# A change to a kernel

A Trainium2 kernel in raw Bass. Each change is traced through the code before it is run; then its result is given, and at the end why.

## The inputs

From the reference program:

~~~python
D_MODEL = 1024
BATCH = 1
SEQ = 512
DEPTH = 2
DEC_BATCH = 8
DEC_SEQ = 8
PAST_LEN = 4096
PAGE_SIZE = 128
CONV_WIDTH = 512
CONV_K = 3
RET_HEADS = 4
RET_DK = 128
RET_DV = 256
RET_QK_WIDTH = RET_HEADS * RET_DK
RET_V_WIDTH = RET_HEADS * RET_DV
RET_CHUNK = 128
MEM_LEN = 256
MEM_HEADS = 4
MEM_HEAD_DIM = 128
MEM_WIDTH = MEM_HEADS * MEM_HEAD_DIM
N_BRANCH = 3
D_FF = 4 * D_MODEL
ROPE_BASE = 10000.0
LN_EPS = 1e-5
GN_EPS = 1e-6
DEEPNORM_ALPHA = (2 * DEPTH) ** 0.25
DEEPNORM_BETA = (8 * DEPTH) ** -0.25
SPLITS = (CONV_WIDTH, CONV_WIDTH, CONV_WIDTH, RET_QK_WIDTH, RET_QK_WIDTH,
          RET_V_WIDTH, RET_V_WIDTH, MEM_WIDTH, N_BRANCH * D_MODEL)
IN_WIDTH = sum(SPLITS)
kernel_name = "hybrid_conv_retention_memory_deepnorm_step"
_drawn_inputs = setup_inputs
def setup_inputs(seed: int = 0) -> dict:
    key = jax.random.key(seed)
    ks = jax.random.split(key, 24)
    f32 = jnp.float32
    nrm = lambda k, shape, scale: jax.random.normal(k, shape, f32) * scale
    return {
        "x_prompt": nrm(ks[0], (BATCH, SEQ, D_MODEL), 1.0),
        "x_sample": nrm(ks[1], (DEC_BATCH, DEC_SEQ, D_MODEL), 1.0),
        "cache_mem_k": nrm(ks[2], (DEPTH, DEC_BATCH, MEM_LEN, MEM_HEADS, MEM_HEAD_DIM), 1.0),
        "cache_mem_v": nrm(ks[3], (DEPTH, DEC_BATCH, MEM_LEN, MEM_HEADS, MEM_HEAD_DIM), 1.0),
        "state_conv": nrm(ks[4], (DEPTH, DEC_BATCH, CONV_K - 1, CONV_WIDTH), 1.0),
        "state_ret": nrm(ks[5], (DEPTH, DEC_BATCH, RET_HEADS, RET_DK, RET_DV), RET_DK ** -0.5),
        "mem_prompt": nrm(ks[6], (BATCH, MEM_LEN, D_MODEL), 1.0),
        "w_in": nrm(ks[7], (DEPTH, D_MODEL, IN_WIDTH), D_MODEL ** -0.5),
        "b_gate": nrm(ks[8], (DEPTH, N_BRANCH * D_MODEL), 0.02),
        "conv_w": nrm(ks[9], (DEPTH, CONV_K, CONV_WIDTH), CONV_K ** -0.5),
        "ret_gn_g": 1.0 + nrm(ks[10], (DEPTH, RET_V_WIDTH), 0.02),
        "w_conv_out": nrm(ks[11], (DEPTH, CONV_WIDTH, D_MODEL), CONV_WIDTH ** -0.5),
        "w_ret_out": nrm(ks[12], (DEPTH, RET_V_WIDTH, D_MODEL), RET_V_WIDTH ** -0.5),
        "w_mem_out": nrm(ks[13], (DEPTH, MEM_WIDTH, D_MODEL), MEM_WIDTH ** -0.5),
        "w_out": nrm(ks[14], (DEPTH, D_MODEL, D_MODEL), DEEPNORM_BETA * D_MODEL ** -0.5),
        "w_mem_kv": nrm(ks[15], (DEPTH, D_MODEL, 2 * MEM_WIDTH), D_MODEL ** -0.5),
        "ln1_g": 1.0 + nrm(ks[16], (DEPTH, D_MODEL), 0.02),
        "ln1_b": nrm(ks[17], (DEPTH, D_MODEL), 0.02),
        "w_up": nrm(ks[18], (DEPTH, D_MODEL, D_FF), D_MODEL ** -0.5),
        "w_down": nrm(ks[19], (DEPTH, D_FF, D_MODEL), DEEPNORM_BETA * D_FF ** -0.5),
        "ln2_g": 1.0 + nrm(ks[20], (DEPTH, D_MODEL), 0.02),
        "ln2_b": nrm(ks[21], (DEPTH, D_MODEL), 0.02),
    }
def setup_inputs(seed=0):
    import zlib
    import numpy as np
    out = dict(_drawn_inputs(seed))
    spreads = {}
    factors = {'b_gate': 8.0, 'ret_gn_g': 8.0}
    for name, (base, spread) in spreads.items():
        noise = np.random.default_rng([zlib.crc32(name.encode()), seed]).standard_normal(out[name].shape)
        drawn = base * np.exp(spread * noise) if base else spread * noise
        out[name] = __import__('jax').numpy.asarray(drawn.astype(out[name].dtype))
    for name, factor in factors.items():
        out[name] = (out[name] * factor).astype(out[name].dtype)
    return out
~~~

## The kernel

This version passes the check below. Parts that the changes do not touch are left out, as marked.

~~~python
import numpy as np
import concourse.bass as bass
from concourse import mybir
F32 = mybir.dt.float32
F32R = mybir.dt.float32r
ALU = mybir.AluOpType
ACT = mybir.ActivationFunctionType
AX = mybir.AxisListType
DEPTH = 2
D = 1024
SEQ, NB, TS = 512, 8, 8
NS = NB * TS
N = NS + SEQ
HALF = N // 2
P = 128
KT = D // P
CW, H, DK, DV, ML = 512, 4, 128, 256, 256
CHUNK = 128
NCH = SEQ // CHUNK
ALPHA = (2 * DEPTH) ** 0.25
LN_EPS, GN_EPS = 1e-5, 1e-6
ATT_SCALE = P ** -0.5
RET_SCALE = DK ** -0.5
LOG_G = [float(np.log1p(-np.exp2(-5.0 - h))) for h in range(H)]
G_CHUNK = [float(np.exp(CHUNK * g)) for g in LOG_G]
G_TS = [float(np.exp(TS * g)) for g in LOG_G]
PAD = NB * (TS + 2) + SEQ + 2
C_CB, C_CC, C_CH, C_RQ, C_MQ, C_GATE = 0, 512, 1024, 1536, 4608, 5120
T_RQK, T_RV, T_RG, T_RO, T_KV, T_MQ, T_CC, T_CH, T_CB = 0, 8, 16, 24, 40, 48, 52, 56, 60
T_AM, T_WO, T_FF, TILES = 64, 96, 104, 168
STATE_RING = 6
GRP = NB // 2
GT = GRP * TS
KV_RING = 5
SHIFT_TILES = 2
LAST_BY_POOL = 3
RING = 4
PIECE = KT * P
K_COS = 0
K_SIN = K_COS + N
K_DMP = K_SIN + N
K_DMS = K_DMP + H * P
K_QDP = K_DMS + H * NS
K_QDS = K_QDP + H * P
K_KDP = K_QDS + H * NS
K_KDS = K_KDP + H
K_ID = K_KDS + H * GRP
K_MEAN = K_ID + P
K_ALL = K_MEAN + P
V_BG, V_GN, V_CONV, V_LG1, V_LB1, V_LG2, V_LB2 = 0, 24, 32, 44, 52, 60, 68
V_ALL = 76
SIDE = [[], [], [], []]
# ... lines 53 to 71 left out
def use(l, bank, tag):
    return l * len(SIDE[bank]) + SIDE[bank].index(tag) + 1
def layers(nc, xT, memT, kT_cache, v_cache, conv_state, ret_state, w_in, w_conv_out, w_ret_out,
# ... lines 75 to 77 left out
    def place(name, shape, dt, offset=None):
        size = 4 * int(np.prod(shape[1:]))
        if offset is None:
            offset, at[0] = at[0], at[0] + (size + 31) // 32 * 32
        return nc.alloc_sbuf_tensor_at(name, shape, dt, offset=offset)
    def here():
        return at[0]
    stage = place("stage", [P, 2, KT, 2 * P], F32)
    w_hi = place("w_hi", [P, RING, PIECE], F32R)
    w_lo = place("w_lo", [P, RING, PIECE], F32R)
    x_hi = place("x_hi", [P, KT, N], F32R)
    x_lo = place("x_lo", [P, KT, N], F32R)
    a_bhi = here()
    b_hi = place("b_hi", [P, KT, N], F32R)
    a_blo = here()
    b_lo = place("b_lo", [P, KT, N], F32R)
# ... lines 94 to 104 left out
    S = place("S", [P, H, DV], F32, a_r + 8192)
    on = place("on", [P, H, DV], F32, a_r + 12288)
    prod = place("prod", [P, 512], F32, a_r + 16384)
    a_g = here()
# ... lines 109 to 114 left out
    def c_at(name, shape, dt, first):
        return place(name, shape, dt, a_c + 4 * first)
# ... lines 117 to 142 left out
    relu = c_at("relu", [P, 2, N], F32, 0)
    relu4 = c_at("relu4", [P, 4, HALF], F32, 0)
    y = c_at("y", [P, KT, N], F32, 2 * N)
    shift = c_at("shift", [P, N], F32, 9728)
    racc, dacc, sqacc, var = (place(n, [P, N], F32, a_g + 4 * N * i)
                              for i, n in enumerate(("racc", "dacc", "sqacc", "var")))
    sq = place("sq", [P, 2, N], F32, a_g + 20 * N)
# ... lines 150 to 167 left out
    per_d = table_sb[:, K_MEAN:K_MEAN + P]
    def const3(first, a, b, p=P):
        return table_sb[0:p, first:first + a * b].rearrange("p (a b) -> p a b", a=a)
    def vcol(i):
        return vec[:, i:i + 1]
# ... lines 173 to 179 left out
    gp = nc.alloc_psum_tensor("gp", [P, 4, 512], F32)
    qb = nc.alloc_psum_tensor("qb", [P, 4, 512], F32)
    def pair(par):
        return gp[:, 2 * par:2 * par + 2, 0:HALF]
    COLS = (slice(0, HALF), slice(HALF, N))
    def halves(ap):
        return ap.rearrange("p (a b) -> p a b", a=2)
    sem = nc.alloc_semaphore
    split_done = sem("split_done")
    tile_done = sem("tile_done")
    pair_free = [sem(f"pair_free{i}") for i in range(2)]
    stage_full = [sem(f"stage_full{i}") for i in range(2)]
    hi_done = sem("hi_done")
# ... lines 193 to 195 left out
    dve_step = sem("dve_step")
# ... lines 197 to 211 left out
    relu_a, hidden_a = sem("relu_a"), sem("hidden_a")
# ... lines 213 to 241 left out
    r_ready, lb1_in = sem("r_ready"), sem("lb1_in")
    y_ready = [sem(f"y_ready{h}") for h in range(2)]
    relu_in = sem("relu_in")
    hid_ready = sem("hid_ready")
    km_out, st_out, tail_out, y_out = sem("km_out"), sem("st_out"), sem("tail_out"), sem("y_out")
    def filled(eng, l, bank, tag):
        eng.wait_ge(side_full[bank], use(l, bank, tag))
    def drained(eng, l, bank, tag):
        eng.wait_ge(side_free[bank], use(l, bank, tag) + 1)
    def tile_is_done(eng, l, t):
        eng.wait_ge(tile_done, l * TILES + t + 1 + RING)
    block_cm = nc.Block()
    block = block_cm.__enter__()
    @block.sync
    def _(sp):
        def load(l, t, half, src):
            sp.wait_ge(split_done, l * TILES + t + 2)
            rows = src.shape[0] * src.shape[1] // P
            sp.dma_start(stage[:, half, 0:rows, :], src.rearrange("l (k p) c -> p (l k) c", p=P)).then_inc(stage_full[half], 16)
        def four(l, t, w, col, rows=slice(0, D)):
            for i in range(2):
                load(l, t + 2 * i, i, w[bass.ds(l, 1), rows, bass.ds(col + i * 2 * P, 2 * P)])
        def x_pair(h, p):
            rows = slice(2 * p * P, (2 * p + 2) * P)
            return dict(out=r[:, 2 * p:2 * p + 2, COLS[h]], in_=xT[rows, COLS[h]].rearrange("(k p) c -> p k c", p=P))
        for q in range(KT):
            rows = slice(q % 4 * 2 * P, (q % 4 + 1) * 2 * P)
            src = w_in[0:1, rows, C_RQ + q // 4 * 2 * P:C_RQ + (q // 4 + 1) * 2 * P]
            sp.dma_start(stage[:, q // 4, q % 4 * 2:q % 4 * 2 + 2, :],
                         src.rearrange("l (k p) c -> p (l k) c", p=P)).then_inc(first_in[q], 16)
        for p in range(KT // 2):
            sp.dma_start(**x_pair(1, p)).then_inc(x_in[1][p], 16)
        sp.dma_start(table_sb[:, 0:K_DMP], table[:, 0:K_DMP]).then_inc(rope_in, 16)
        four(0, 4 + T_RQK, w_in, 512 + C_RQ)
        sp.dma_start(table_sb[:, K_DMP:K_ALL], table[:, K_DMP:K_ALL]).then_inc(table_in, 16)
        for l in range(DEPTH):
            for j in range(2 if l == 0 else 0, 6):
                four(l, j * 4 + T_RQK, w_in, j * 512 + C_RQ)
            for j in range(2):
                four(l, j * 8 + T_RO, w_in, j * 512 + C_GATE + D)
                four(l, j * 8 + T_RO + 4, w_ret_out, j * 512)
            for j in range(2):
                four(l, j * 4 + T_KV, w_mem_kv, j * 512)
            four(l, T_MQ, w_in, C_MQ)
            four(l, T_CC, w_in, C_CC)
            for j in range(2):
                four(l, j * 4 + T_CH, w_in, j * (C_CB - C_CH) + C_CH)
            for br, w in ((0, w_conv_out), (1, w_mem_out)):
                for j in range(4):
                    load(l, j * 4 + T_AM + 16 * br, 0,
                         w_in[bass.ds(l, 1), :, bass.ds(j * 2 * P + C_GATE + 2 * D * br, 2 * P)])
                    load(l, j * 4 + T_AM + 16 * br + 2, 1, w[bass.ds(l, 1), :, bass.ds(j * 2 * P, 2 * P)])
            for j in range(2):
                four(l, j * 4 + T_WO, w_out, j * 512)
            for g in range(4):
                for j in range(2):
                    four(l, g * 16 + j * 4 + T_FF, w_up, g * D + j * 512)
                for j in range(2):
                    four(l, g * 16 + j * 4 + T_FF + 8, w_down, j * 512, bass.ds(g * D, D))
        for h in range(2):
            for k in range(KT):
                sp.wait_ge(y_ready[h], k + 1)
                sp.dma_start(yT[k * P:(k + 1) * P, COLS[h]], y[:, k, COLS[h]]).then_inc(y_out, 16)
        sp.wait_ge(y_out, 32 * KT)
        sp.wait_ge(km_out, 32 * DEPTH)
        sp.wait_ge(st_out, 16 * DEPTH)
        sp.wait_ge(tail_out, 16 * DEPTH)
        for i in range(STATE_RING):
            sp.wait_ge(s_out_done[i], 16 * state_loads(i) * DEPTH)
    @block.gpsimd
    def _(pool):
        pool.sem_inc(split_done, RING)
        def split_four(l, first, rows=(KT, KT), high_made=False):
            n = l * TILES + first
            for s in range(RING):
                pool.wait_ge(tile_done, n + s + 1)
                if s % 2 == 0 and not high_made:
                    pool.wait_ge(stage_full[s // 2], l * (TILES * 4) + first * 4 + 16)
                pool.sem_inc(split_begun, 1)
                nk = rows[s // 2]
                raw = stage[:, s // 2, 0:nk, (s % 2) * P:(s % 2 + 1) * P]
                hi, lo = (w[:, s, 0:nk * P].rearrange("p (k c) -> p k c", k=nk) for w in (w_hi, w_lo))
                if not high_made:
                    nc.gpsimd.tensor_scalar(hi, raw, 1.0, 1.0, ALU.mult, ALU.mult).then_inc(hi_done, 1)
                pool.wait_ge(hi_done, n + s + 1)
                for k in range(0, nk, 2):
                    ins = nc.gpsimd.tensor_tensor(lo[:, k:k + 2, :], raw[:, k:k + 2, :],
                                                  hi[:, k:k + 2, :].bitcast(F32), ALU.subtract)
                ins.then_inc(split_done, 1)
        def layer(l, last):
            with pool.Fori(0, T_KV // RING - 1) as it:
                split_four(l, it * RING + RING)
            with pool.Fori(0, 2) as it:
                split_four(l, it * RING + T_KV, high_made=True)
            with pool.Fori(0, (T_AM - T_MQ) // RING) as it:
                split_four(l, it * RING + T_MQ)
            with pool.Fori(0, (T_WO - T_AM) // RING) as it:
                split_four(l, it * RING + T_AM, rows=(KT, KT // 2))
            with pool.Fori(0, (TILES - T_WO) // RING + 1 - last) as it:
                split_four(l, it * RING + T_WO)
        for q in range(KT):
            pool.wait_ge(first_hi, q + 1)
            for k in (q % 4 * 2, q % 4 * 2 + 1):
                hi, lo = (w[:, q // 4 * 2:q // 4 * 2 + 2, k * P:(k + 1) * P] for w in (w_hi, w_lo))
                ins = nc.gpsimd.tensor_tensor(lo, stage[:, q // 4, k, :].rearrange("p (s c) -> p s c", s=2),
                                              hi.bitcast(F32), ALU.subtract)
            ins.then_inc(first_split, 1)
            if q % 4 == 3:
                pool.wait_ge(first_split, q + 1)
                pool.sem_inc(stage_full[q // 4], 16)
                pool.sem_inc(hi_done, 2)
                pool.sem_inc(split_done, 2)
        with pool.Fori(0, DEPTH - 1) as l:
            layer(l, False)
        layer(DEPTH - 1, True)
        pool.wait_ge(last_mean_in, 1)
        for k in range(LAST_BY_POOL, KT):
            nc.gpsimd.tensor_tensor(r[:, k, COLS[1]], r[:, k, COLS[1]], racc[:, COLS[1]],
                                    ALU.subtract).then_inc(last_centred, 1)
    @block.tensor
    def _(pe):
        mm = nc.tensor.matmul
        pe.sem_inc(tile_done, RING)
        def product(l, t, half_t, i, hi, lo, nk=KT, wait_k=None, within=None):
            pe.wait_ge(split_done, l * TILES + t + 1 + RING)
            pe.wait_ge(pair_free[i % 2], l * (TILES // 2) + half_t + 1)
            n, last = 0, None
            for k in range(nk):
                if wait_k is not None:
                    wait_k(k)
                for w, x in ((w_hi, hi), (w_hi, lo), (w_lo, hi)):
                    for half in range(2):
                        last = mm(gp[:, 2 * (i % 2) + half, 0:HALF], w[:, i % 4, k * P:(k + 1) * P],
                                  x(k, half), start=(n == 0), stop=(n == 3 * nk - 1))
                    n += 1
                if within is not None and k == nk // 2 - 1:
                    within()
            last.then_inc(tile_done, 1)
        def half_product(l, t, part):
            i = t % 2
            if part == 0:
                pe.wait_ge(split_done, l * TILES + t + 1 + RING)
                pe.wait_ge(pair_free[i], l * (TILES // 2) + t // 2 + 1)
            for k in range(part * KT // 2, (part + 1) * KT // 2):
# ... lines 386 to 401 left out
        def four_a(l, t, ks_between):
            if l == 0 and t == T_RQK:
                for two in range(2):
                    pe.wait_ge(pair_free[two], 1)
                    for k in range(KT):
                        pe.wait_ge(first_split, 4 * two + k // 2 + 1)
                        pe.wait_ge(x_ready[0], k + 1)
                        for j in (2 * two, 2 * two + 1):
                            last = half_rows(j, 0, *X, [k])
                            if k == KT - 1:
                                last.then_inc(half_done, 1)
                return
            for j in range(2):
                may_start_a(l, t, j)
            for k in range(KT):
                pe.wait_ge(x_ready[0], x_count(l, t) + k + 1)
                for j in range(2):
                    last = half_rows(j, 0, *X, [k])
                    if k == KT - 1:
                        last.then_inc(half_done, 1)
                if k == KT // 2 - 1:
                    ks_between()
            for j in (2, 3):
                may_start_a(l, t, j)
                half_rows(j, 0, *X, range(KT)).then_inc(half_done, 1)
        def four_b(l, t, bank_free):
            for j in range(2):
                pe.wait_ge(bank_free, l * 4 + j + 1)
            for k in range(KT):
                pe.wait_ge(x_ready[1], x_count(l, t) + k + 1)
                for j in range(2):
                    last = half_rows(j, 1, *X, [k])
                    if k == KT - 1:
                        last.then_inc(tile_done, 1)
            for j in (2, 3):
                pe.wait_ge(bank_free, l * 4 + j + 1)
                half_rows(j, 1, *X, range(KT)).then_inc(tile_done, 1)
        def x_count(l, t):
            return l * 16 + (8 if t >= T_FF else 0)
        def closing_four(l, t, x, hi, lo):
            for j in range(4):
                may_start_a(l, t, j)
                half_rows(j, 0, hi, lo, range(KT)).then_inc(half_done, 1)
            for j in range(4):
                pe.wait_ge(added_a, l * 8 + 4 * x + j + 1)
                last = half_rows(j, 1, hi, lo, range(KT // 2))
                if j == 0:
                    norm_stats(l, x, 0)
                last = half_rows(j, 1, hi, lo, range(KT // 2, KT))
                last.then_inc(tile_done, 1)
        def tiles_of(buf, first=None):
# ... lines 453 to 457 left out
        X = (tiles_of(x_hi), tiles_of(x_lo))
        B = (tiles_of(b_hi), tiles_of(b_lo))
        M = (tiles_of(m_hi), tiles_of(m_lo))
        def take(l, bank, tag):
            pe.wait_ge(side_free[bank], use(l, bank, tag))
        def f32(out, lhsT, rhs, start=True, stop=True, shared=False):
            return mm(out, lhsT, rhs, start=start, stop=stop, **({"skip_group_check": True} if shared else {}))
        def average(bank, rows, start=True, stop=True):
# ... lines 466 to 468 left out
        def norm_shift(l, x):
            pe.wait_ge(shift_sum, l * 2 + x + 1)
            for h in range(2):
                take(l, h, ("shift", x))
                average(h, racc[:, COLS[h]])
        def norm_stats(l, x, h):
            n, cols = l * 2 + x, COLS[h]
            pe.wait_ge(half_sum[h], n + 1)
            take(l, h, ("mean", x))
            average(h, dacc[:, cols], stop=False)
            pe.wait_ge(half_sq_added[h], n * 3 + 3)
            take(l, 2 + h, ("sq", x))
            average(2 + h, sqacc[:, cols], stop=False)
            if h == 0:
                pe.wait_ge(added_a, n * 4 + 4)
            else:
                pe.wait_ge(pair_free[1], l * (TILES // 2) + (T_FF, TILES)[x] // 2 + 1)
            average(h, r[:, KT - 1, cols], start=False)
            pe.wait_ge(half_sq[h], n * 4 + 4)
            average(2 + h, sq[:, (KT - 1) % 2, cols], start=False)
        def transpose(out, in_, p=P):
            return nc.tensor.transpose(out, in_, ident[0:p, 0:p])
        def flip(out, in_, p=P):
            return f32(out, in_, ident[0:p, 0:p])
        for l in range(DEPTH):
# ... lines 494 to 523 left out
            def swish(i, part):
                half_product(l, T_RG + i, part)
            def ret_gate(i, part):
                half_product(l, T_RO + i, part)
# ... lines 528 to 570 left out
            def sample_out(h, g):
                return qb[h * GT:(h + 1) * GT, 2, g * DV:(g + 1) * DV]
# ... lines 573 to 697 left out
            Z = (tiles_of(b_hi, 0), tiles_of(b_lo, 0))
            Y = (tiles_of(b_hi, 4), tiles_of(b_lo, 4))
# ... lines 700 to 812 left out
            for i in range(4):
                product(l, T_WO + i, (T_WO + i) // 2, i, *M,
                        wait_k=(lambda k: pe.wait_ge(m_ready, l * 8 + k + 1)) if i == 0 else None,
                        within=(lambda: norm_shift(l, 0)) if i == SHIFT_TILES else None)
            closing_four(l, T_WO + 4, 0, *M)
            def mlp(g, first=False, last=False):
                if first:
                    four_a(l, T_FF, ks_between=lambda: norm_stats(l, 0, 1))
                    four_b(l, T_FF, relu_a)
                for i in range(4 * first, 8):
                    product(l, g * 16 + T_FF + i, g * 8 + (T_FF + i) // 2, i, *X)
                for i in range(4 if last else 8):
                    product(l, g * 16 + T_FF + 8 + i, g * 8 + (T_FF + 8 + i) // 2, i, *B,
                            wait_k=(lambda k: pe.wait_ge(hid_ready, l * 32 + g * 8 + k + 1 + 2)) if i == 0 else None,
                            within=(lambda: norm_shift(l, 1)) if last and i == SHIFT_TILES else None)
                if last:
                    closing_four(l, TILES - 4, 1, *B)
            mlp(0, first=True)
            with pe.Fori(1, 3) as g:
                mlp(g)
            mlp(3, last=True)
            if l == DEPTH - 1:
                norm_stats(l, 1, 1)
    @block.scalar
    def _(act):
        act_fn = nc.scalar.activation
        for p in range(KT // 2):
            rows = slice(2 * p * P, (2 * p + 2) * P)
            act.dma_start(r[:, 2 * p:2 * p + 2, COLS[0]],
                          xT[rows, COLS[0]].rearrange("(k p) c -> p k c", p=P)).then_inc(x_in[0][p], 16)
        for q in range(KT):
            act.wait_ge(first_in[q], 16)
            hi = w_hi[:, q // 4 * 2:q // 4 * 2 + 2, q % 4 * 2 * P:(q % 4 + 1) * 2 * P]
            act_fn(hi.rearrange("p s (k c) -> p k s c", k=2),
                   stage[:, q // 4, q % 4 * 2:q % 4 * 2 + 2, :].rearrange("p k (s c) -> p k s c", s=2),
                   ACT.Copy).then_inc(first_hi, 1)
        def free_pair(ins, i):
            ins.then_inc(pair_free[i % 2], 1)
# ... lines 851 to 854 left out
        for l in range(DEPTH):
# ... lines 856 to 859 left out
            def rot_first_half(l, j):
                act.wait_ge(half_done, l * 16 + j + 1)
                act.wait_ge(rot_done, l * 8 + 2)
                turn(l, j, lambda p: gp[p, j, 0:HALF], rot4[:, j]).then_inc(rot_a, 1)
            if l == 0:
                for j in range(4):
# ... lines 866 to 1075 left out
            def norm(x, start_next):
# ... lines 1077 to 1130 left out
                if last:
                    act_fn(racc[:, COLS[1]], qb[:, 1, 0:HALF], ACT.Copy).then_inc(last_mean_in, 1)
                root_of(1)
                if last:
# ... lines 1135 to 1146 left out
            def relu_first_half(j):
                act.wait_ge(half_done, l * 16 + 8 + j + 1)
                act.wait_ge(hid_ready, l * 32 + 2)
                act_fn(relu4[:, j, :], gp[:, j, 0:HALF], ACT.Relu).then_inc(relu_a, 1)
            act_fn(lb1_scaled[:, :], vec[:, V_LB1:V_LB1 + KT], ACT.Copy, scale=ALPHA).then_inc(lb1_in, 1)
            norm(0, relu_first_half)
            def residual(k):
                if k == 0:
                    act.wait_ge(lb1_in, l + 1)
                for h in range(2):
                    act.wait_ge(x_ready[h], l * 16 + 8 + k + 1)
                act_fn(r[:, k, :], r[:, k, :], ACT.Identity, bias=lb1_scaled[:, k:k + 1], scale=ALPHA).then_inc(r_ready, 1)
            def relu_tile(g, i):
                tile_is_done(act, l, g * 16 + T_FF + i)
                act.wait_ge(hid_ready, l * 32 + g * 8 + i + 1)
                act_fn(halves(relu[:, i % 2, :]), pair(i % 2), ACT.Relu).then_inc(relu_in, 1)
                act.wait_ge(relu_in, l * 32 + g * 8 + i + 1)
                act.sem_inc(pair_free[i % 2], 1)
            for j in range(4):
                tile_is_done(act, l, T_FF + j)
                act.wait_ge(hidden_a, l * 4 + j + 1)
                act_fn(relu4[:, j, :], gp[:, j, 0:HALF], ACT.Relu).then_inc(relu_in, 1)
                act.wait_ge(relu_in, l * 32 + j + 1)
                act.sem_inc(pair_free[j // 2], 1)
            for i in range(4, 8):
                residual(2 * i - 8)
                residual(2 * i - 7)
                relu_tile(0, i)
            with act.Fori(1, 4) as g:
                for i in range(8):
                    relu_tile(g, i)
            norm(1, (lambda j: rot_first_half(l + 1, j)) if l < DEPTH - 1 else (lambda j: None))
    @block.vector
    def _(dve):
        vec_ = nc.vector
        steps = [0]
        def link(ins):
            steps[0] += 1
            ins.then_inc(dve_step, 1)
            dve.wait_ge(dve_step, steps[0])
        def split(hi, lo, x):
            link(vec_.tensor_copy(hi, x))
            return vec_.tensor_tensor(lo, x, hi.bitcast(F32), ALU.subtract)
# ... lines 1190 to 1195 left out
        for h in range(2):
            for k in range(KT):
                if k % 2 == 0:
                    dve.wait_ge(x_in[h][k // 2], 16)
                split(x_hi[:, k, COLS[h]], x_lo[:, k, COLS[h]], r[:, k, COLS[h]]).then_inc(x_ready[h], 1)
        dve.wait_ge(rope_in, 16)
        for h in range(2):
            dve.wait_ge(x_ready[h], 8)
        for l in range(DEPTH):
# ... lines 1205 to 1407 left out
            def scores(b0):
                return qb[:, b0:b0 + 2, :].rearrange("p a (b c) -> p (a b) c", b=2)
# ... lines 1410 to 1491 left out
                def less_shift(m):
                    return vec_.tensor_tensor(r[:, m, :], r[:, m, :], shift[:, :], ALU.subtract)
                def add_sum(k, cols=slice(0, N)):
                    return vec_.tensor_tensor(dacc[:, cols], dacc[:, cols], r[:, k, cols], ALU.add)
# ... lines 1496 to 1632 left out
            def merged_ahead(m):
                dve.wait_ge(scaled_in, l * 8 + m + 1)
                link(vec_.scalar_tensor_tensor(r[:, m, :], x_lo[:, m, :].bitcast(F32), ALPHA, r[:, m, :], ALU.mult, ALU.add))
            dve.wait_ge(m_ready, l * 8 + 8)
            norm(0, merged_ahead)
            def group(g, first_step, first=False, last=False):
                n = [0]
                def glink(ins):
                    n[0] += 1
                    ins.then_inc(dve_step, 1)
                    dve.wait_ge(dve_step, first_step + n[0])
                def hidden(i, t, cols):
                    glink(vec_.tensor_tensor(t, t, t, ALU.mult))
                    glink(vec_.tensor_copy(b_hi[:, i, cols], t))
                    return vec_.tensor_tensor(b_lo[:, i, cols], t, b_hi[:, i, cols].bitcast(F32), ALU.subtract)
                if first:
                    for j in range(4):
                        dve.wait_ge(relu_a, l * 4 + j + 1)
                        hidden(j, relu4[:, j, :], COLS[0]).then_inc(hidden_a, 1)
                    for j in range(4):
                        dve.wait_ge(relu_in, l * 32 + j + 1)
                        hidden(j, relu4[:, j, :], COLS[1]).then_inc(hid_ready, 1)
                for i in range(4 * first, 8):
                    dve.wait_ge(relu_in, l * 32 + g * 8 + i + 1)
                    hidden(i, relu[:, i % 2, :], slice(0, N)).then_inc(hid_ready, 1)
                if first:
                    dve.wait_ge(r_ready, l * 8 + 8)
                if not last:
                    for m in range(KT):
                        tile_is_done(dve, l, g * 16 + T_FF + 8 + m)
                        vec_.tensor_tensor(halves(r[:, m, :]), halves(r[:, m, :]), pair(m % 2),
                                           ALU.add).then_inc(pair_free[m % 2], 1)
                return n[0]
            base = steps[0] + group(0, steps[0], first=True)
            with dve.Fori(1, 3) as g:
                per = group(g, g * 16 + (base - 16))
                assert per == 16
            steps[0] = base + 2 * per
            steps[0] += group(3, steps[0], last=True)
            norm(1, lambda m: None)
            if l < DEPTH - 1:
                for h in range(2):
                    dve.wait_ge(x_ready[h], l * 16 + 24)
    block_cm.__exit__(None, None, None)
def state_loads(slot):
    return len(range(slot, NB, STATE_RING))
def kv_loads(slot):
    return len(range(slot, 2 * NB, KV_RING))
def shape_table():
    t = np.zeros((P, K_ALL), np.float32)
    pos = np.concatenate([np.tile(4096 + np.arange(TS), NB), np.arange(SEQ)]).astype(np.float32)
# ... lines 1684 to 1703 left out
def kernel(**inputs):
# ... lines 1705 to 1708 left out
    def columns(x):
        return x.reshape(DEPTH, -1, P).transpose(0, 2, 1)
    ins = {
        "xT": c(np.concatenate([a["x_sample"].reshape(NS, D), a["x_prompt"].reshape(SEQ, D)]).T),
        "memT": c(a["mem_prompt"].reshape(ML, D).T),
        "kT_cache": c(a["cache_mem_k"].transpose(0, 1, 4, 3, 2).reshape(DEPTH, NB, P, H * ML)),
        "v_cache": c(a["cache_mem_v"].reshape(DEPTH, NB, ML, CW)),
        "conv_state": c(a["state_conv"].reshape(DEPTH, NB, 2, 4, P).transpose(0, 4, 3, 1, 2).reshape(DEPTH, P, 64)),
# ... lines 1717 to 1719 left out
        ins[w] = c(a[w])
# ... lines 1721 to 1727 left out
    args = [nc.dram_tensor(f"in_{n}", x.shape, F32, kind="ExternalInput").ap() for n, x in ins.items()]
    args += [nc.dram_tensor(f"out_{n}", s, F32, kind="ExternalOutput").ap() for n, s in outs.items()]
# ... lines 1730 to 1740 left out
~~~

## The check

Each version is built for the chip and then run in the instruction-level simulator with its race detector on. The run must end, and the outputs must be finite and agree with the reference within bounds. A version can fail by a data race, a semaphore race, a deadlock, NaN or inf, wrong values, a read of memory that it has not written, or a refusal by the build. The simulator fills memory that was never written with NaN and refuses most reads of bytes that still belong to an earlier tile.

## Change 1, to the kernel above

~~~diff
--- before.py
+++ after.py
@@ -29,6 +29,7 @@
 T_RQK, T_RV, T_RG, T_RO, T_KV, T_MQ, T_CC, T_CH, T_CB = 0, 8, 16, 24, 40, 48, 52, 56, 60
 T_AM, T_WO, T_FF, TILES = 64, 96, 104, 168
 STATE_RING = 6
+SEVEN = ((0, 0), (1, 0), (None, 1), (None, 2), (1, 1), (None, 3), (None, 4))
 GRP = NB // 2
 GT = GRP * TS
 KV_RING = 5
@@ -143,6 +144,12 @@
     relu = c_at("relu", [P, 2, N], F32, 0)
     relu4 = c_at("relu4", [P, 4, HALF], F32, 0)
     y = c_at("y", [P, KT, N], F32, 2 * N)
+    s_hi = c_at("s_hi", [P, 4, 4, HALF], F32R, 2 * N)
+    s_lo = c_at("s_lo", [P, 4, 4, HALF], F32R, 2 * N + 16 * HALF)
+    x_sum = c_at("x_sum", [P, 2, N], F32, 2 * N + 32 * HALF)
+    s_raw = place("s_raw", [P, 4, HALF], F32, a_g)
+    part = place("part", [P, 4, HALF], F32, a_g + 4 * 4 * HALF)
+    relu_odd = place("relu_odd", [P, 2, N], F32, a_g + 4 * 8 * HALF)
     shift = c_at("shift", [P, N], F32, 9728)
     racc, dacc, sqacc, var = (place(n, [P, N], F32, a_g + 4 * N * i)
                               for i, n in enumerate(("racc", "dacc", "sqacc", "var")))
@@ -242,6 +249,11 @@
     r_ready, lb1_in = sem("r_ready"), sem("lb1_in")
     y_ready = [sem(f"y_ready{h}") for h in range(2)]
     relu_in = sem("relu_in")
+    s_made, s_high, s_split = sem("s_made"), sem("s_high"), sem("s_split")
+    b12_in, t_made, t_high, t_split = sem("b12_in"), sem("t_made"), sem("t_high"), sem("t_split")
+    raw_high, raw_split = sem("raw_high"), sem("raw_split")
+    prod_done, part_in, quarter_made = sem("prod_done"), sem("part_in"), sem("quarter_made")
+    act_made, act_high = sem("act_made"), sem("act_high")
     hid_ready = sem("hid_ready")
     km_out, st_out, tail_out, y_out = sem("km_out"), sem("st_out"), sem("tail_out"), sem("y_out")
     def filled(eng, l, bank, tag):
@@ -250,6 +262,24 @@
         eng.wait_ge(side_free[bank], use(l, bank, tag) + 1)
     def tile_is_done(eng, l, t):
         eng.wait_ge(tile_done, l * TILES + t + 1 + RING)
+    def pair_no(l, g, p):
+        return (l * 3 + g - 1) * 4 + p
+    def seven_slot(w, n):
+        return w[:, n // 2, n % 2 * 4 * P:(n % 2 + 1) * 4 * P].rearrange("p (k c) -> p k c", k=4)
+    def quarter(p, k_half, column):
+        return stage[:, p % 2, 4 * k_half:4 * k_half + 4, column * P:(column + 1) * P]
+    def pair_landed(eng, l, g, p):
+        t = T_FF + 16 * g + 2 * p
+        eng.wait_ge(stage_full[p % 2], l * (TILES * 4) + (t - t % 4) * 4 + 16)
+    def seven_free(eng, l, g, p, n):
+        if p == 0:
+            tile_is_done(eng, l, T_FF + 16 * g - 4 + n // 2)
+        else:
+            eng.wait_ge(prod_done, 7 * pair_no(l, g, p - 1) + n + 1)
+    def t_sum(i):
+        return qb[:, i, :].rearrange("p (k c) -> p k c", k=4)
+    def relu_of(p):
+        return (relu, relu_odd)[p % 2]
     block_cm = nc.Block()
     block = block_cm.__enter__()
     @block.sync
@@ -311,10 +341,16 @@
     @block.gpsimd
     def _(pool):
         pool.sem_inc(split_done, RING)
-        def split_four(l, first, rows=(KT, KT), high_made=False):
+        def split_four(l, first, rows=(KT, KT), high_made=False, behind=None):
             n = l * TILES + first
             for s in range(RING):
-                pool.wait_ge(tile_done, n + s + 1)
+                if behind is None:
+                    pool.wait_ge(tile_done, n + s + 1)
+                else:
+                    pool.wait_ge(prod_done, 7 * behind[1] + min(2 * s + 2, 7))
+                    if s == 1:
+                        for i in (1, 0):
+                            hidden_low(l, behind[0], 2, i)
                 if s % 2 == 0 and not high_made:
                     pool.wait_ge(stage_full[s // 2], l * (TILES * 4) + first * 4 + 16)
                 pool.sem_inc(split_begun, 1)
@@ -328,6 +364,20 @@
                     ins = nc.gpsimd.tensor_tensor(lo[:, k:k + 2, :], raw[:, k:k + 2, :],
                                                   hi[:, k:k + 2, :].bitcast(F32), ALU.subtract)
                 ins.then_inc(split_done, 1)
+        def raw_low(l, g, p, i):
+            n = (0, 1, 4)[i]
+            q = pair_no(l, g, p)
+            raw = quarter(p, *SEVEN[n])
+            hi, lo = seven_slot(w_hi, n), seven_slot(w_lo, n)
+            pool.wait_ge(raw_high, 3 * q + i + 1)
+            for k in (0, 2):
+                ins = nc.gpsimd.tensor_tensor(lo[:, k:k + 2, :], raw[:, k:k + 2, :], hi[:, k:k + 2, :].bitcast(F32),
+                                              ALU.subtract)
+            ins.then_inc(raw_split, 1)
+        def hidden_low(l, g, p, i):
+            pool.wait_ge(act_high, 2 * pair_no(l, g, p) + 2 - i)
+            nc.gpsimd.tensor_tensor(b_lo[:, 2 * p + i, :], relu_of(p)[:, i, :], b_hi[:, 2 * p + i, :].bitcast(F32),
+                                    ALU.subtract).then_inc(hid_ready, 1)
         def layer(l, last):
             with pool.Fori(0, T_KV // RING - 1) as it:
                 split_four(l, it * RING + RING)
@@ -337,8 +387,24 @@
                 split_four(l, it * RING + T_MQ)
             with pool.Fori(0, (T_WO - T_AM) // RING) as it:
                 split_four(l, it * RING + T_AM, rows=(KT, KT // 2))
-            with pool.Fori(0, (TILES - T_WO) // RING + 1 - last) as it:
+            with pool.Fori(0, (T_FF + 16 - T_WO) // RING) as it:
                 split_four(l, it * RING + T_WO)
+            for g in range(1, 4):
+                for p in range(4):
+                    raw_low(l, g, p, 0)
+                    if p >= 2:
+                        hidden_low(l, g, p - 2, 1)
+                    raw_low(l, g, p, 1)
+                    if p >= 2:
+                        hidden_low(l, g, p - 2, 0)
+                    raw_low(l, g, p, 2)
+                    pool.wait_ge(t_made, 4 * pair_no(l, g, p) + 4)
+                    pool.sem_inc(hi_done, 2)
+                    pool.sem_inc(split_done, 2)
+                split_four(l, T_FF + 16 * g + 8, behind=(g, pair_no(l, g, 3)))
+                split_four(l, T_FF + 16 * g + 12)
+            if not last:
+                split_four(l, TILES)
         for q in range(KT):
             pool.wait_ge(first_hi, q + 1)
             for k in (q % 4 * 2, q % 4 * 2 + 1):
@@ -351,9 +417,8 @@
                 pool.sem_inc(stage_full[q // 4], 16)
                 pool.sem_inc(hi_done, 2)
                 pool.sem_inc(split_done, 2)
-        with pool.Fori(0, DEPTH - 1) as l:
-            layer(l, False)
-        layer(DEPTH - 1, True)
+        for l in range(DEPTH):
+            layer(l, l == DEPTH - 1)
         pool.wait_ge(last_mean_in, 1)
         for k in range(LAST_BY_POOL, KT):
             nc.gpsimd.tensor_tensor(r[:, k, COLS[1]], r[:, k, COLS[1]], racc[:, COLS[1]],
@@ -815,22 +880,62 @@
                         wait_k=(lambda k: pe.wait_ge(m_ready, l * 8 + k + 1)) if i == 0 else None,
                         within=(lambda: norm_shift(l, 0)) if i == SHIFT_TILES else None)
             closing_four(l, T_WO + 4, 0, *M)
+            def seven_products(g, p):
+                q, half_t = pair_no(l, g, p), (T_FF + 16 * g + 2 * p) // 2
+                a, b, c = (0, 3)[p % 2], 2, 1
+                def rows_of(k_half, half):
+                    return [[x[:, 4 * k_half + k, COLS[half]] for k in range(4)] for x in (x_hi, x_lo)]
+                def rows_sum(i):
+                    return [[x[:, i, k, :] for k in range(4)] for x in (s_hi, s_lo)]
+                def one(n, bank, rows, start):
+                    hi, lo = rows
+                    for k in range(4):
+                        for m, (w, x) in enumerate(((w_hi, hi), (w_hi, lo), (w_lo, hi))):
+                            last = mm(gp[:, bank, 0:HALF], seven_slot(w, n)[:, k, :], x[k], start=(start and k == m == 0),
+                                      stop=(k == 3 and m == 2), **({} if start else {"skip_group_check": True}))
+                    last.then_inc(prod_done, 1)
+                pe.wait_ge(raw_split, 3 * q + 1)
+                pe.wait_ge(pair_free[0], l * (TILES // 2) + half_t + 1)
+                one(0, a, rows_of(0, 0), True)
+                pe.wait_ge(raw_split, 3 * q + 2)
+                pe.wait_ge(pair_free[1], l * (TILES // 2) + half_t + 1)
+                one(1, b, rows_of(1, 0), True)
+                pe.wait_ge(t_split, 4 * q + 1)
+                one(2, c, rows_sum(0), True)
+                pe.wait_ge(t_split, 4 * q + 2)
+                pe.wait_ge(part_in, 4 * q + 1)
+                one(3, a, rows_sum(1), False)
+                pe.wait_ge(raw_split, 3 * q + 3)
+                pe.wait_ge(part_in, 4 * q + 2)
+                one(4, c, rows_sum(3), False)
+                pe.wait_ge(t_split, 4 * q + 3)
+                pe.wait_ge(part_in, 4 * q + 3)
+                one(5, a, rows_sum(2), False)
+                pe.wait_ge(t_split, 4 * q + 4)
+                pe.wait_ge(quarter_made, 4 * q + 1)
+                one(6, b, rows_of(1, 1), True)
+                pe.sem_inc(tile_done, 2)
             def mlp(g, first=False, last=False):
                 if first:
                     four_a(l, T_FF, ks_between=lambda: norm_stats(l, 0, 1))
                     four_b(l, T_FF, relu_a)
-                for i in range(4 * first, 8):
-                    product(l, g * 16 + T_FF + i, g * 8 + (T_FF + i) // 2, i, *X)
+                    for i in range(4, 8):
+                        product(l, T_FF + i, (T_FF + i) // 2, i, *X)
+                else:
+                    if g == 1:
+                        pe.wait_ge(s_split, l * 4 + 4)
+                    for p in range(4):
+                        seven_products(g, p)
                 for i in range(4 if last else 8):
                     product(l, g * 16 + T_FF + 8 + i, g * 8 + (T_FF + 8 + i) // 2, i, *B,
-                            wait_k=(lambda k: pe.wait_ge(hid_ready, l * 32 + g * 8 + k + 1 + 2)) if i == 0 else None,
+                            wait_k=(lambda k: pe.wait_ge(hid_ready, l * 32 + g * 8 + (k + 1 if first else k // 2 * 2 + 2)
+                                                         + 2)) if i == 0 else None,
                             within=(lambda: norm_shift(l, 1)) if last and i == SHIFT_TILES else None)
                 if last:
                     closing_four(l, TILES - 4, 1, *B)
             mlp(0, first=True)
-            with pe.Fori(1, 3) as g:
-                mlp(g)
-            mlp(3, last=True)
+            for g in range(1, 4):
+                mlp(g, last=(g == 3))
             if l == DEPTH - 1:
                 norm_stats(l, 1, 1)
     @block.scalar
@@ -1158,23 +1263,78 @@
                 act_fn(r[:, k, :], r[:, k, :], ACT.Identity, bias=lb1_scaled[:, k:k + 1], scale=ALPHA).then_inc(r_ready, 1)
             def relu_tile(g, i):
                 tile_is_done(act, l, g * 16 + T_FF + i)
-                act.wait_ge(hid_ready, l * 32 + g * 8 + i + 1)
+                act.wait_ge(hid_ready, l * 32 + i + 1)
                 act_fn(halves(relu[:, i % 2, :]), pair(i % 2), ACT.Relu).then_inc(relu_in, 1)
-                act.wait_ge(relu_in, l * 32 + g * 8 + i + 1)
+                act.wait_ge(relu_in, l * 8 + i + 1)
                 act.sem_inc(pair_free[i % 2], 1)
             for j in range(4):
                 tile_is_done(act, l, T_FF + j)
                 act.wait_ge(hidden_a, l * 4 + j + 1)
                 act_fn(relu4[:, j, :], gp[:, j, 0:HALF], ACT.Relu).then_inc(relu_in, 1)
-                act.wait_ge(relu_in, l * 32 + j + 1)
+                act.wait_ge(relu_in, l * 8 + j + 1)
                 act.sem_inc(pair_free[j // 2], 1)
             for i in range(4, 8):
                 residual(2 * i - 8)
                 residual(2 * i - 7)
                 relu_tile(0, i)
-            with act.Fori(1, 4) as g:
-                for i in range(8):
-                    relu_tile(g, i)
+            for k in range(4):
+                act.wait_ge(s_made, l * 4 + k + 1)
+                if k:
+                    act.wait_ge(s_split, l * 4 + k)
+                act_fn(s_hi[:, :, k, :], s_raw[:, :, :], ACT.Copy).then_inc(s_high, 1)
+            def raw_to_bank(g, p):
+                q = pair_no(l, g, p)
+                pair_landed(act, l, g, p)
+                if q:
+                    act.wait_ge(t_split, 4 * q - 1)
+                act_fn(t_sum(2), quarter(p, 0, 1), ACT.Copy).then_inc(b12_in, 1)
+            def seven_high(g, p, n):
+                q = pair_no(l, g, p)
+                seven_free(act, l, g, p, n)
+                k_half, i = SEVEN[n]
+                if k_half is not None:
+                    act_fn(seven_slot(w_hi, n), quarter(p, k_half, i), ACT.Copy).then_inc(raw_high, 1)
+                else:
+                    act.wait_ge(t_made, 4 * q + i)
+                    act_fn(seven_slot(w_hi, n), t_sum((0, 1, 2, 3)[i - 1]), ACT.Copy).then_inc(t_high, 1)
+            def keep_part(q, n, bank, i):
+                act.wait_ge(prod_done, 7 * q + n + 1)
+                if q:
+                    act.wait_ge(quarter_made, 4 * (q - 1) + 4)
+                act_fn(part[:, i, :], gp[:, bank, 0:HALF], ACT.Copy).then_inc(part_in, 1)
+            def hidden_high(g, p, i):
+                q = pair_no(l, g, p)
+                act.wait_ge(act_made, 2 * q + 2 - i)
+                act_fn(b_hi[:, 2 * p + i, :], relu_of(p)[:, i, :], ACT.Copy).then_inc(act_high, 1)
+            for g in range(1, 4):
+                raw_to_bank(g, 0)
+                for n in range(7):
+                    seven_high(g, 0, n)
+                for p in range(4):
+                    q, a, more = pair_no(l, g, p), (0, 3)[p % 2], p < 3
+                    if more:
+                        raw_to_bank(g, p + 1)
+                    keep_part(q, 0, a, 0)
+                    if more:
+                        seven_high(g, p + 1, 0)
+                    if p:
+                        hidden_high(g, p - 1, 0)
+                    if more:
+                        seven_high(g, p + 1, 1)
+                    keep_part(q, 2, 1, 1)
+                    if more:
+                        seven_high(g, p + 1, 2)
+                    keep_part(q, 3, a, 2)
+                    if more:
+                        seven_high(g, p + 1, 3)
+                        seven_high(g, p + 1, 4)
+                    keep_part(q, 5, a, 3)
+                    if more:
+                        seven_high(g, p + 1, 5)
+                    hidden_high(g, p, 1)
+                    if more:
+                        seven_high(g, p + 1, 6)
+                hidden_high(g, 3, 0)
             norm(1, (lambda j: rot_first_half(l + 1, j)) if l < DEPTH - 1 else (lambda j: None))
     @block.vector
     def _(dve):
@@ -1635,40 +1795,121 @@
                 link(vec_.scalar_tensor_tensor(r[:, m, :], x_lo[:, m, :].bitcast(F32), ALPHA, r[:, m, :], ALU.mult, ALU.add))
             dve.wait_ge(m_ready, l * 8 + 8)
             norm(0, merged_ahead)
-            def group(g, first_step, first=False, last=False):
-                n = [0]
-                def glink(ins):
-                    n[0] += 1
-                    ins.then_inc(dve_step, 1)
-                    dve.wait_ge(dve_step, first_step + n[0])
-                def hidden(i, t, cols):
-                    glink(vec_.tensor_tensor(t, t, t, ALU.mult))
-                    glink(vec_.tensor_copy(b_hi[:, i, cols], t))
-                    return vec_.tensor_tensor(b_lo[:, i, cols], t, b_hi[:, i, cols].bitcast(F32), ALU.subtract)
-                if first:
-                    for j in range(4):
-                        dve.wait_ge(relu_a, l * 4 + j + 1)
-                        hidden(j, relu4[:, j, :], COLS[0]).then_inc(hidden_a, 1)
-                    for j in range(4):
-                        dve.wait_ge(relu_in, l * 32 + j + 1)
-                        hidden(j, relu4[:, j, :], COLS[1]).then_inc(hid_ready, 1)
-                for i in range(4 * first, 8):
-                    dve.wait_ge(relu_in, l * 32 + g * 8 + i + 1)
-                    hidden(i, relu[:, i % 2, :], slice(0, N)).then_inc(hid_ready, 1)
-                if first:
-                    dve.wait_ge(r_ready, l * 8 + 8)
-                if not last:
+            def hidden(i, t, cols):
+                link(vec_.tensor_tensor(t, t, t, ALU.mult))
+                link(vec_.tensor_copy(b_hi[:, i, cols], t))
+                return vec_.tensor_tensor(b_lo[:, i, cols], t, b_hi[:, i, cols].bitcast(F32), ALU.subtract)
+            def down(g, m):
+                tile_is_done(dve, l, g * 16 + T_FF + 8 + m)
+                vec_.tensor_tensor(halves(r[:, m, :]), halves(r[:, m, :]), pair(m % 2),
+                                   ALU.add).then_inc(pair_free[m % 2], 1)
+            def row_sums(k):
+                for i in range(2):
+                    ins = vec_.tensor_tensor(x_sum[:, i, :], x_hi[:, 4 * i + k, :].bitcast(F32),
+                                             x_lo[:, 4 * i + k, :].bitcast(F32), ALU.add)
+                link(ins)
+                (a11, a12), (a21, a22) = ([x_sum[:, i, COLS[h]] for i in range(2)] for h in range(2))
+                link(vec_.tensor_tensor(s_raw[:, 0, :], a21, a22, ALU.add))
+                vec_.tensor_tensor(s_raw[:, 2, :], a11, a21, ALU.subtract)
+                link(vec_.tensor_tensor(s_raw[:, 1, :], s_raw[:, 0, :], a11, ALU.subtract))
+                vec_.tensor_tensor(s_raw[:, 3, :], a12, s_raw[:, 1, :], ALU.subtract).then_inc(s_made, 1)
+            def row_sums_low(k):
+                dve.wait_ge(s_high, l * 4 + k + 1)
+                vec_.tensor_tensor(s_lo[:, :, k, :], s_raw[:, :, :], s_hi[:, :, k, :].bitcast(F32),
+                                   ALU.subtract).then_inc(s_split, 1)
+                dve.wait_ge(s_split, l * 4 + k + 1)
+            def weight_sum(g, p, i):
+                q = pair_no(l, g, p)
+                minus = vec_.tensor_tensor
+                if i == 1:
+                    pair_landed(dve, l, g, p)
+                    dve.wait_ge(b12_in, q + 1)
+                    ins = minus(t_sum(0), t_sum(2), quarter(p, 0, 0), ALU.subtract)
+                elif i == 2:
+                    ins = minus(t_sum(1), quarter(p, 1, 1), t_sum(0), ALU.subtract)
+                elif i == 3:
+                    ins = minus(t_sum(2), quarter(p, 1, 1), t_sum(2), ALU.subtract)
+                else:
+                    ins = minus(t_sum(3), quarter(p, 1, 0), t_sum(1), ALU.subtract)
+                ins.then_inc(t_made, 1)
+                dve.wait_ge(t_made, 4 * q + i)
+            def sum_low(g, p, i):
+                q, n = pair_no(l, g, p), (2, 3, 5, 6)[i - 1]
+                dve.wait_ge(t_high, 4 * q + i)
+                vec_.tensor_tensor(seven_slot(w_lo, n), t_sum(i - 1), seven_slot(w_hi, n).bitcast(F32),
+                                   ALU.subtract).then_inc(t_split, 1)
+            def quarter_out(g, p, which):
+                q = pair_no(l, g, p)
+                t, a = relu_of(p), (0, 3)[p % 2]
+                n, parts, i, bank, column, half = ((2, 1, 0, 2, 0, 0), (5, 3, 2, 1, 1, 0),
+                                                   (6, 4, 1, a, 1, 1), (7, 4, 3, 2, 0, 1))[which]
+                if which == 0:
+                    dve.wait_ge(hid_ready, l * 32 + g * 8 + max(2 * p - 2, 0) + 2)
+                dve.wait_ge(prod_done, 7 * q + n)
+                dve.wait_ge(part_in, 4 * q + parts)
+                vec_.tensor_tensor(t[:, column, COLS[half]], part[:, i, :], gp[:, bank, 0:HALF],
+                                   ALU.add).then_inc(quarter_made, 1)
+                dve.wait_ge(quarter_made, 4 * q + which + 1)
+                if which % 2:
+                    dve.sem_inc(pair_free[which // 2], 1)
+            def squared(p, i):
+                t = relu_of(p)[:, i, :]
+                vec_.scalar_tensor_tensor(t, t, 0.0, t, ALU.max, ALU.mult).then_inc(act_made, 1)
+            def up_projection(g):
+                for p in range(4):
+                    more = p < 3
+                    if more:
+                        weight_sum(g, p + 1, 1)
+                    quarter_out(g, p, 0)
+                    if more:
+                        sum_low(g, p + 1, 1)
+                        weight_sum(g, p + 1, 2)
+                        weight_sum(g, p + 1, 3)
+                        sum_low(g, p + 1, 2)
+                        weight_sum(g, p + 1, 4)
+                    quarter_out(g, p, 1)
+                    quarter_out(g, p, 2)
+                    squared(p, 1)
+                    if more:
+                        sum_low(g, p + 1, 3)
+                    quarter_out(g, p, 3)
+                    squared(p, 0)
+                    if more:
+                        sum_low(g, p + 1, 4)
+                for i in (1, 0):
+                    dve.wait_ge(act_high, 2 * pair_no(l, g, 3) + 2 - i)
+                    vec_.tensor_tensor(b_lo[:, 6 + i, :], relu_odd[:, i, :], b_hi[:, 6 + i, :].bitcast(F32),
+                                       ALU.subtract).then_inc(hid_ready, 1)
+            for j in range(4):
+                dve.wait_ge(relu_a, l * 4 + j + 1)
+                hidden(j, relu4[:, j, :], COLS[0]).then_inc(hidden_a, 1)
+            for j in range(4):
+                dve.wait_ge(relu_in, l * 8 + j + 1)
+                hidden(j, relu4[:, j, :], COLS[1]).then_inc(hid_ready, 1)
+            for i in range(4, 8):
+                dve.wait_ge(relu_in, l * 8 + i + 1)
+                hidden(i, relu[:, i % 2, :], slice(0, N)).then_inc(hid_ready, 1)
+            dve.wait_ge(r_ready, l * 8 + 8)
+            for g in range(4):
+                if g:
+                    up_projection(g)
+                if g < 3:
                     for m in range(KT):
-                        tile_is_done(dve, l, g * 16 + T_FF + 8 + m)
-                        vec_.tensor_tensor(halves(r[:, m, :]), halves(r[:, m, :]), pair(m % 2),
-                                           ALU.add).then_inc(pair_free[m % 2], 1)
-                return n[0]
-            base = steps[0] + group(0, steps[0], first=True)
-            with dve.Fori(1, 3) as g:
-                per = group(g, g * 16 + (base - 16))
-                assert per == 16
-            steps[0] = base + 2 * per
-            steps[0] += group(3, steps[0], last=True)
+                        down(g, m)
+                        if g == 0 and m < 4:
+                            row_sums(m)
+                            row_sums_low(m)
+                        if m == 4:
+                            weight_sum(g + 1, 0, 1)
+                        elif m == 5:
+                            sum_low(g + 1, 0, 1)
+                            weight_sum(g + 1, 0, 2)
+                            weight_sum(g + 1, 0, 3)
+                            sum_low(g + 1, 0, 2)
+                            weight_sum(g + 1, 0, 4)
+                        elif m == 6:
+                            sum_low(g + 1, 0, 3)
+                    sum_low(g + 1, 0, 4)
             norm(1, lambda m: None)
             if l < DEPTH - 1:
                 for h in range(2):
~~~

### Trace

1. Hunks in order.
 - `SEVEN` table added.
 - New buffers: `s_hi`, `s_lo`, `x_sum` in the c area; `s_raw`, `part`, `relu_odd` at `a_g`.
 - Sixteen semaphores added.
 - Helpers: `pair_no`, `seven_slot` (halves of ring slots of `w_hi`/`w_lo`), `quarter` (part of `stage`), `pair_landed`, `seven_free`, `t_sum` (bank i of `qb`), `relu_of`.
 - Pool: `split_four(behind=)`, `raw_low`, `hidden_low`, a g/p loop, layers unrolled.
 - PE: `seven_products` on `gp` banks 0 to 3.
 - ACT: `raw_to_bank`, `seven_high`, `keep_part`, `hidden_high`; `relu_in` counts change.
 - DVE: `row_sums`, `weight_sum`, `sum_low`, `quarter_out`, `squared`, `up_projection`.

2. Is the seven-product algebra right? Let A[half,k] be x and B[k,col] the weights. `row_sums` gives S1=A21+A22, S2=S1-A11, S3=A11-A21, S4=A12-S2 in slots 0, 1, 2, 3. `weight_sum` gives T1=B12-B11, T2=B22-T1, T3=B22-B12 and B21-T2=-T4. Products: bank a takes P1=A11·B11, then += S2·T2, then += S3·T3. Bank 2 takes A12·B21, later A22·(-T4). Bank 1 takes S1·T1, then += S4·B22. Outputs: `part` 0 + bank 2 = C11; `part` 2 + bank 1 = C12; `part` 1 + bank a = C22; `part` 3 + bank 2 = C21. All four agree with Winograd's form, and the column/half entries (0,0), (1,0), (1,1), (0,1) match.

3. Do the continued groups keep their bits? Only `one(0)`, `one(1)`, `one(2)`, `one(6)` start, each in its own bank, and HALF is 288 of 512 columns. Per the Trainium skill's PSUM page, `first_mm` clears only its own bank. No open group is cleared.

4. `gp` reuse. For p=0 `pair_free[0]` covers `down(g-1,6)` and `pair_free[1]` covers `down(g-1,7)`. For p=1, bank 3 was covered by p=0's `pair_free[1]` wait. For p=2, bank 0 was last read by `quarter_out(g,0,2)`, before p=1's `which == 1` on DVE, whose increment PE awaits. Bank 1 and bank 2 are covered by `which` 1 and 3. Mid-pair, `one(3)`, `one(4)`, `one(5)` wait `part_in` 4q+1, 4q+2, 4q+3, and `one(6)` waits `quarter_made` 4q+1. ACT's read of bank a at `keep_part(q, 5, a, 3)` precedes DVE's through `parts` = 4. Closed.

5. `qb` as `t_sum`: can ACT and DVE read a bank together? ACT reads bank 0 after `t_made` 4q+1; DVE's next access is `sum_low` 1, behind `t_high` 4q+1, and `weight_sum` 2 comes after that. Bank 1: `weight_sum` 4 follows `sum_low` 2. Bank 2: `raw_to_bank` waits `t_split` 4q-1, the previous pair's `sum_low` 3. Bank 3: `sum_low` 4 waits `t_high` 4q+4. Each VectorE operation has one PSUM input. The closing `norm_shift(l, 1)` follows `one(6)`, which waited `t_split` 4q+4. Closed.

6. Weight slots. For p=0, `seven_free` waits for tile T_FF+16g-4+n//2, the last user of slot n//2. For p>0 it waits `prod_done` 7(q-1)+n+1. `split_four(behind)` waits 7q+2, 7q+4, 7q+6, 7q+7 for slots 0 to 3, covering products 0,1 then 2,3 then 4,5 then 6. Closed.

7. Who lets SP overwrite `stage`? `load` waits `split_done` >= l*TILES+t+2. Take l=0, g=1, p=0: tiles 120, 121. The load for tile 124 goes into `stage[:, 0]` and waits 126. Before the pair `split_done` is 124; Pool's `pool.sem_inc(split_done, 2)` makes it exactly 126. So that increment alone releases the DMA.

8. Is every reader of `stage[:, 0]` finished by then? ACT: `raw_high` 3q+3 was awaited in `raw_low(..., 2)`, and `b12_in` lies behind `t_made`. DVE: `t_made` 4q+4 was awaited. Pool itself: `raw_low(l, g, p, 2)` issues two subtracts reading `quarter(p, 1, 1)`, the second with `.then_inc(raw_split, 1)`. Next come `pool.wait_ge(t_made, ...)`, `pool.sem_inc(hi_done, 2)` and `pool.sem_inc(split_done, 2)`.

9. Does `t_made` 4q+4 imply that the subtracts have finished? It comes from `weight_sum` 4 on DVE, whose inputs are `t_sum(1)` and `quarter`; nothing there waits `raw_split` 3q+3. Only PE's `one(4)` does. At g=1, p=0 DVE may already have made it at m=5, so the wait passes at once.
 The PSUM page of the Trainium skill says semaphore operations run on the sequencer, which waits only for dispatch of earlier engine instructions, so such an increment is no completion signal. The old first-block code has `pool.wait_ge(first_split, q + 1)` ahead of the same `sem_inc` calls, ACT has `act.wait_ge(relu_in, ...)` before `act.sem_inc`, and `quarter_out` waits `quarter_made`. The new Pool loop has no wait on `raw_split`.
 So the DMA for tile 124 into `stage[:, 0]` is unordered with Pool's read of rows 4 to 7, columns 128 to 255 of that half. The same happens at later p wherever another load follows.

10. PE's bare `pe.sem_inc(tile_done, 2)`: does it guard memory early? The slots are guarded by `prod_done`, and the first later `tile_done` waits concern the down tiles, incremented by their own matmuls. Closed.

11. `hid_ready` in g>=1: Pool increments it for p=0, 1, 2 and DVE for p=3. PE waits 8g+6+2 at k=4. Must Pool's p=2 increments precede DVE's? Pool does them inside `split_four` at s=1 after `prod_done` 7q+4. DVE's p=3 follows `act_high`, itself behind `prod_done` 7q+7. `quarter_out` for p=3 asks only 8g+4+2, that is p=0 and 1. No edge joins the two, so the k=4 wait can be met by DVE's pair while `b_lo` tiles 4, 5 are unwritten. This is a second fault, later in time.

12. Overlaps: `shift` (float 9728) lies inside `s_lo` (5760 to 10368), but the second `norm_shift` follows `one(5)` of the last pair. `relu_odd` overlaps `sq`; the bodies of `norm` are left out. `relu_of` reuse at p=2 waits hidden p=0 by 8g+2+2, and p=3 waits p=1. `part` reuse waits `quarter_made` 4q. `relu_in` is now 8 per layer, matching `l * 8`. The size of the c area is left out.

13. Weighing: the algebra, banks and slots close. Two orders are missing: `split_done` released before Pool's last read of `stage` (step 9), met at g=1, p=0 in layer 0, and the ambiguous `hid_ready` wait (step 11), met at the end of g=1. The first is met earlier and on every pair followed by a load. The forecast is a data race on `stage` between SP's DMA and Pool's subtract, with a semaphore race as the runner-up.

Verdict before the run: it fails with a data race (chance of passing: 22 in 100).

### Result

The version failed with a semaphore race.

~~~text
SemaphoreRace: Pool (I-837) increments semaphore 100:split_done from 124 to 126 and is not ordered after SP (I-267)'s wait for it >= 124, which can be met by Pool (I-823) (incremented it to 124) and also by this update: on hardware the wait may pass after either.
~~~

## Trying a fix

Step 9 found the missing `raw_split` wait. SP's wait for 124 belongs to tile 122; Pool's bare increment to 126 may overtake completion of I-823. Step 11's `hid_ready` needs an order as well. Pairs also skip `split_begun`, 24 per layer, which likely starves a left-out waiter.

~~~diff
--- before.py
+++ after.py
@@ -400,4 +400,6 @@
                     raw_low(l, g, p, 2)
                     pool.wait_ge(t_made, 4 * pair_no(l, g, p) + 4)
+                    pool.wait_ge(raw_split, 3 * pair_no(l, g, p) + 3)
+                    pool.sem_inc(split_begun, 2)
                     pool.sem_inc(hi_done, 2)
                     pool.sem_inc(split_done, 2)
@@ -1877,4 +1879,5 @@
                     if more:
                         sum_low(g, p + 1, 4)
+                dve.wait_ge(hid_ready, l * 32 + g * 8 + 6 + 2)
                 for i in (1, 0):
                     dve.wait_ge(act_high, 2 * pair_no(l, g, 3) + 2 - i)
~~~

`raw_split` 3q+3 completes after I-823 and after Pool's reads of `stage`, so the increment to 126 follows both. DVE's last two `hid_ready` increments now follow Pool's six, and Pool reaches those without DVE's closing loop, so no cycle appears. `split_begun` returns to 168 per layer, in case a left-out waiter expects it. The remaining risk is a reader or buffer overlap in the left-out norm code, or another race that the first one hid. Chance of passing: 72 in 100.

The patched version passed the check.

The run confirms that the `raw_split` wait orders the increment in the message; the patched version was not run on a chip. The patch cures that fault and keeps the seven products. The `hid_ready` wait closes step 11's gap, though no run tested it alone. The `split_begun` hunk guesses at left-out waiters and is unproven. "168 per layer" is false: in the last layer `split_four` and the pairs together cover 164 tiles.

## Why change 1 failed

The deciding rule is the race check's: an increment that a wait did not count is safe when ordered after that wait, or after the increments that it counted. `raw_split` gives the second order, because Pool's queue is FIFO. Before the change the subtracts carried the increments themselves, and the first block awaited `first_split`. A chip could be harmed by a DMA overwriting unread weights.

The trace in hindsight. Steps 8 and 9 found the bare `pool.sem_inc(split_done, 2)` and the missing `raw_split` wait, but step 7 went wrong with "Before the pair `split_done` is 124; Pool's `pool.sem_inc(split_done, 2)` makes it exactly 126". That assumed tile 119's increment had already landed. Only SP's wait for 126 was examined; the still open wait for 124 was not.

Step 6's own counts would have shown it: product 6 alone is tied to tile 119, and `t_made` 4 does not need product 6's weights. Step 13 therefore ranked a data race on `stage` first, although the semaphore conflict arises at the increment itself, before any DMA it releases.

Step 11's second fault, the `hid_ready` wait that DVE's pair can meet in place of Pool's, stands by the code. The message does not show it, and the patched version does not have it: DVE now waits for Pool's p=2 increments.

Three slips had no effect on the verdict. Step 1 miscounted: the diff adds fourteen semaphores, not sixteen. Step 3 says that the four starting products each have their own bank, but `one(1)` and `one(6)` both start in bank 2; `one(6)` waits for `quarter_made` 4q+1, after which the first value there has been read. Step 11 puts `act_high` behind `prod_done` 7q+7, but for column 1 it needs only 7q+6, since `squared(p, 1)` comes before `quarter_out(g, p, 3)`.

To carry over. When increments attached to engine instructions are replaced by a bare sequencer increment on the same semaphore, check that it is ordered after the engine's earlier attached increments, or after the waits that count them. Examine every wait still open at the lower counts, as well as the wait that the new increment is meant to release.
